# A change to a kernel

A Trainium2 kernel in Tile. Each change is traced through the code before it is run; then its result is given, and at the end why.

## The inputs

From the reference program:

~~~python
D_MODEL = 1024
BATCH = 1
SEQ = 2048
DEPTH = 1
GLA_HEADS = 4
GLA_DK = 64
GLA_DV = 128
GLA_GATE_RANK = 16
GLA_GATE_TAU = 16.0
GLA_CHUNK = 64
GLA_QK = GLA_HEADS * GLA_DK
GLA_V = GLA_HEADS * GLA_DV
ATTN_HEADS = 8
ATTN_HEAD_DIM = 64
ATTN_DIM = ATTN_HEADS * ATTN_HEAD_DIM
DILATED_PAIRS = ((128, 1), (512, 4), (2048, 16))
ATTN_BLOCK = 128
MIX_WIDTH = GLA_V + ATTN_DIM
IN_SPLITS = (GLA_QK, GLA_QK, GLA_V, GLA_V, GLA_GATE_RANK, ATTN_DIM, ATTN_DIM, ATTN_DIM)
IN_WIDTH = sum(IN_SPLITS)
D_FF = 2816
CONV_WIDTH = 3
N_MOD = 6
EPS = 1e-6
kernel_name = "hybrid_gla_dilated_attn_convffn_block"
_drawn_inputs = setup_inputs
def setup_inputs(seed: int = 0) -> dict:
    key = jax.random.key(seed)
    ks = jax.random.split(key, 17)
    f32 = jnp.float32
    L = DEPTH
    def nrm(k, shape, scale):
        return jax.random.normal(k, shape, f32) * scale
    return {
        "x": nrm(ks[0], (BATCH, SEQ, D_MODEL), 1.0),
        "c": nrm(ks[1], (BATCH, D_MODEL), 1.0),
        "w_ada": nrm(ks[2], (L, D_MODEL, N_MOD * D_MODEL), 0.5 * D_MODEL ** -0.5),
        "b_ada": nrm(ks[3], (L, N_MOD * D_MODEL), 0.02),
        "norm1_g": 1.0 + nrm(ks[4], (L, D_MODEL), 0.02),
        "w_in": nrm(ks[5], (L, D_MODEL, IN_WIDTH), D_MODEL ** -0.5),
        "gla_w_gate": nrm(ks[6], (L, GLA_GATE_RANK, GLA_QK), GLA_GATE_RANK ** -0.5),
        "gla_b_gate": nrm(ks[7], (L, GLA_QK), 0.02),
        "gla_norm_g": 1.0 + nrm(ks[8], (L, GLA_DV), 0.02),
        "q_norm_g": 1.0 + nrm(ks[9], (L, ATTN_HEAD_DIM), 0.02),
        "k_norm_g": 1.0 + nrm(ks[10], (L, ATTN_HEAD_DIM), 0.02),
        "w_out": nrm(ks[11], (L, MIX_WIDTH, D_MODEL), MIX_WIDTH ** -0.5),
        "norm2_g": 1.0 + nrm(ks[12], (L, D_MODEL), 0.02),
        "w_up": nrm(ks[13], (L, D_MODEL, 2 * D_FF), D_MODEL ** -0.5),
        "conv_w": nrm(ks[14], (L, CONV_WIDTH, 2 * D_FF), CONV_WIDTH ** -0.5),
        "conv_b": nrm(ks[15], (L, 2 * D_FF), 0.02),
        "w_down": nrm(ks[16], (L, D_FF, D_MODEL), D_FF ** -0.5),
    }
def setup_inputs(seed=0):
    import zlib
    import numpy as np
    out = dict(_drawn_inputs(seed))
    spreads = {}
    factors = {'norm1_g': 8.0,
     'gla_b_gate': 8.0,
     'gla_norm_g': 8.0,
     'q_norm_g': 8.0,
     'k_norm_g': 8.0,
     'norm2_g': 8.0,
     'conv_b': 8.0}
    for name, (base, spread) in spreads.items():
        noise = np.random.default_rng([zlib.crc32(name.encode()), seed]).standard_normal(out[name].shape)
        drawn = base * np.exp(spread * noise) if base else spread * noise
        out[name] = __import__('jax').numpy.asarray(drawn.astype(out[name].dtype))
    for name, factor in factors.items():
        out[name] = (out[name] * factor).astype(out[name].dtype)
    return out
~~~

## The kernel

This version passes the check below. Parts that the changes do not touch are left out, as marked.

~~~python
import math
from contextlib import ExitStack
import numpy as np
import concourse.bass as bass
import concourse.tile as tile
from concourse import mybir
from concourse.masks import make_identity
F32 = mybir.dt.float32
F32R = mybir.dt.float32r
U32 = mybir.dt.uint32
AF = mybir.ActivationFunctionType
ALU = mybir.AluOpType
AX = mybir.AxisListType
PSUM = bass.MemoryType.PSUM
DRAM = bass.MemoryType.DRAM
P = 128
T = 512
NCH = 4
KD = 8
NF = 22
EPS = 1e-6
BIG = 1e30
GATE = 6
FIRST = (0, 1, 2, 3)
ORDER0 = "g0 g1 g2 g3 V0 q0 q1 W0 q2 q3 V1 q4 q5 q6 q7 W1".split()
ORDER = "W0 V0 q0 q1 q2 g0 q3 V1 q4 g1 q5 q6 g2 q7 g3 W1".split()
CONST_COLS = {}
TC = dict(schedule_with_timeline_sim=True)
def const_table():
    cols = {}
# ... lines 31 to 33 left out
    def win(t, d):
        rel = np.concatenate([t[:, None] + P - t[None, :], t[:, None] - t[None, :]], 1).astype(np.float64)
        return np.where((rel >= 0) & (rel <= P), -d * rel, -BIG)
# ... lines 37 to 67 left out
def mask_table():
    p = np.arange(P) % 32
    q = np.arange(32)
    ms = []
    for s in (16, 8, 4, 2, 1):
        same = p[:, None] // (2 * s) == q[None, :] // (2 * s)
        ms.append(same & (p[:, None] % (2 * s) < s) & (q[None, :] % (2 * s) >= s))
    return np.ascontiguousarray(np.concatenate(ms, 1).astype(np.uint32))
CONSTS = const_table()
MASKS = mask_table()
def beside(a, na, b, nb):
    acc = 0.0
    done = object()
    for _ in b:
        acc += na / nb
        while acc >= 1.0:
            acc -= 1.0
            if next(a, done) is done:
                acc = -1e9
    for _ in a:
        pass
def along(a, na, b, nb):
    acc = 0.0
    done = object()
    for _ in b:
        acc += na / nb
        while acc >= 1.0:
            acc -= 1.0
            if next(a, done) is done:
                acc = -1e9
        yield
    for _ in a:
        pass
def chain(*gs):
    for g in gs:
        yield from g
class K:
    def __init__(self, tc, A, ctx):
        self.tc, self.nc, self.A, self.ctx = tc, tc.nc, A, ctx
        pool = lambda name, bufs, **kw: ctx.enter_context(tc.tile_pool(name=name, bufs=bufs, **kw))
# ... lines 108 to 116 left out
        self.at = pool("at", 1)
# ... lines 118 to 121 left out
    def cload(self, name, shape, dt=F32):
        t = self.const.tile(list(shape), dt, name=name + "_sb")
        self.nc.sync.dma_start(t, self.A[name])
        return t
    def C(self, name):
        o, n = CONST_COLS[name]
        return self.ct[:, o:o + n]
    def pa(self, name="psa"):
        return self.psa.tile([P, T], F32, name="psa")
    def pg(self):
        return self.psg.tile([P, T], F32, name="psg")
    def copy(self, out, in_):
        self.evac += 1
        if self.evac % 2:
            self.nc.scalar.copy(out, in_)
        else:
            self.nc.vector.tensor_copy(out, in_)
    def consts(self):
        nc, A = self.nc, self.A
        self.ct = self.const.tile(list(CONSTS.shape), F32, name="consts_sb")
# ... lines 142 to 145 left out
        self.halo = self.const.tile([P, 44, 2], F32, name="halo")
        self.qg = self.cload("q_norm_g", [P, 1])
        self.kg = self.cload("k_norm_g", [P, 1])
        self.qgs = self.const.tile([P, 4], F32, name="qgs")
        nc.vector.tensor_scalar(self.qgs, self.C("qsc"), self.qg[:, 0:1], -0.5, op0=ALU.mult, op1=ALU.mult)
        self.kgs = self.const.tile([P, 1], F32, name="kgs")
        nc.vector.tensor_scalar(self.kgs, self.kg, -0.5, None, op0=ALU.mult)
        self.gw = self.const.tile([17, 256], F32, name="gw")
        nc.sync.dma_start(self.gw[0:16], A["gla_w_gate"])
        nc.sync.dma_start(self.gw[16:17], A["gla_b_gate"])
        self.gB = self.const.tile([P, 4, P], F32, name="gB")
# ... lines 157 to 159 left out
        self.blk = self.const.tile([P, P], F32R, name="blk")
        nc.vector.tensor_copy(self.blk, self.C("blk"))
        self.st = self.const.tile([P, 4, P], F32, name="state")
        nc.vector.memset(self.st, 0.0)
        self.sb = []
        for i in range(2):
            t = self.const.tile([P, 4, P], F32, name=f"sbd{i}")
            nc.vector.memset(t, 0.0)
            self.sb.append(t)
    def scratch(self):
        d = lambda n, s: self.dr.tile(list(s), F32, name=n)
        self.D = []
        for c in range(NCH):
            self.D.append(dict(
                gq=d(f"gq{c}", [2, P, T]), gk=d(f"gk{c}", [2, P, T]), gv=d(f"gv{c}", [T, T]), rg=d(f"rg{c}", [T, T]),
                la=d(f"la{c}", [T, 256]),
                q=d(f"q{c}", [4, P, T]), qn=d(f"qn{c}", [4, P, T]), k=d(f"k{c}", [4, P, T]), kn=d(f"kn{c}", [4, P, T]), k4=d(f"k4{c}", [4, P, T]), v=d(f"v{c}", [4, T, P]),
                y=d(f"y{c}", [8, P, T]), x1=d(f"x1{c}", [8, P, T])))
    def wslot(self, src, n=1024, spare=None):
        nc = self.nc
        raw = self.wraw.tile([P, 1088], F32, name="wraw")
        (nc.gpsimd if self.planned else nc.sync).dma_start(raw[:, :n], src)
        if spare is None:
            hi = self.whi.tile([P, 1088], F32R, name="whi")
            lo = self.wlo.tile([P, 1088], F32R, name="wlo")
        else:
            hi, lo = spare[:, 0:1024], spare[:, 1024:2048]
        nc.scalar.copy(hi[:, :n], raw[:, :n])
        nc.vector.tensor_tensor(lo[:, :n], raw[:, :n], hi[:, :n].bitcast(F32), op=ALU.subtract)
        return hi, lo
    def wblock(self, src, k, m, spare=None):
        hi, lo = self.wslot(src, k * m, spare)
        vh = hi[:, :k * m].rearrange("p (k m) -> p k m", k=k)
        vl = lo[:, :k * m].rearrange("p (k m) -> p k m", k=k)
        return [(vh[:, i], vl[:, i]) for i in range(k)]
# ... lines 195 to 208 left out
        def down(g):
            n = min(4, NF - 4 * g)
            yield from (("w_down", (4 * g + q,), n, 1024 // n) for q in range(n))
        def ffn(c):
            for g in range(6):
                for f in range(4 * g, min(4 * g + 4, NF)):
                    yield from (("w_up", (f + NF * half,), KD, P) for half in range(2))
                if g:
                    yield from down(g - 1)
            if c == NCH - 1:
                yield from down(5)
# ... lines 220 to 228 left out
    def weights(self, name, *idx, ahead=3):
        while len(self.wready) <= self.wpos + ahead and self.wleft:
            n, i, k, m = self.wleft.pop(0)
            self.wready.append(((n, i), self.wblock(self.A[n][i], k, m)))
        key, w = self.wready[self.wpos]
        assert key == (name, idx), (key, name, idx)
        self.wready[self.wpos] = None
        self.wpos += 1
        return w
    def mm3(self, ps, ws, hs, first=True, shared=False):
        nc = self.nc
        n = len(ws)
        for k in range(n):
            (wh, wl), (hh, hl) = ws[k], hs[k]
            nc.tensor.matmul(ps, wh, hh, start=first and k == 0, stop=False, skip_group_check=shared)
            nc.tensor.matmul(ps, wh, hl, start=False, stop=False, skip_group_check=shared)
            self.lastmm = nc.tensor.matmul(ps, wl, hh, start=False, stop=k == n - 1, skip_group_check=shared)
    def ada_setup(self):
        nc, c = self.nc, self.A["c"]
        self.cond = self.const.tile([P, 1024], F32, name="cond")
        nc.sync.dma_start(self.cond, bass.AP(tensor=c.tensor, offset=c.offset, ap=[[0, P], [1, 1024]]))
        self.n1 = self.cload("norm1_g", [P, KD])
        self.n2 = self.cload("norm2_g", [P, KD])
        self.ba = self.cload("b_ada", [P, 48])
        self.ones = self.const.tile([P, P], F32, name="ones")
        nc.vector.memset(self.ones, 1.0 / 1024)
        self.eps = self.const.tile([P, 1], F32, name="eps")
        nc.vector.memset(self.eps, EPS)
        th = self.at.tile([P, 1024], F32, name="big", bufs=4)
        tanh = nc.scalar.activation(th, self.cond, AF.Tanh, scale=0.5)
        pre = nc.scalar.preload_act_table_set("natural_log_exp_and_others")
        self.tc.add_manual_dep(pre.ins, tanh.ins.name, mybir.DependencyInfo(mybir.DependencyClass.Sync, mybir.DependencyReason.DATA))
        nc.vector.scalar_tensor_tensor(self.cond, th, 1.0, self.cond, op0=ALU.add, op1=ALU.mult)
        self.mod = self.const.tile([P, 48], F32, name="mod")
        self.G1 = self.const.tile([P, KD], F32, name="G1")
        self.G2 = self.const.tile([P, KD], F32, name="G2")
    def after(self, inst):
        self.tc.add_manual_dep(inst.ins, self.gate_ins.ins.name, mybir.DependencyInfo(mybir.DependencyClass.Sync, mybir.DependencyReason.DATA))
    def ada(self, b, raws):
        nc = self.nc
        n = 1024 // len(raws)
        for i, raw in enumerate(raws):
            ld = nc.sync.dma_start(raw, self.A["w_ada"][b][:, i * n:(i + 1) * n])
        yield
        m = self.mod[:, b:b + 1]
        for i, raw in enumerate(raws):
            self.last = nc.vector.tensor_tensor_reduce(raw, raw, self.cond[:, i * n:(i + 1) * n], 0.5, m if i else 0.0, ALU.mult, ALU.add, m)
        self.ada_end(b)
    def ada_end(self, b):
        nc = self.nc
        m = self.mod[:, b:b + 1]
        nc.vector.tensor_tensor(m, m, self.ba[:, b:b + 1], op=ALU.add)
        for j, G, g in ((1, self.G1, self.n1), (4, self.G2, self.n2)):
            if b // KD == j:
                k = b % KD
                nc.vector.scalar_tensor_tensor(G[:, k:k + 1], m, 1.0, g[:, k:k + 1], op0=ALU.add, op1=ALU.mult)
    def ada_late(self):
        nc = self.nc
        parts = [(b, j) for i in (2, 4, 3, 5) for b in range(8 * i, 8 * i + KD) for j in range(2)]
        cols = lambda j: slice(j * T, (j + 1) * T)
        raws = []
        for n in range(len(parts) + 2):
            if n < len(parts):
                b, j = parts[n]
                raw = self.gp.tile([P, T], F32, name="wada", tag=("ghi", "glo")[j])
# ... lines 294 to 297 left out
            if n >= 2:
# ... lines 299 to 301 left out
                self.tc.add_manual_dep(t.ins, self.lastmm.ins.name, mybir.DependencyInfo(mybir.DependencyClass.Sync, mybir.DependencyReason.DATA))
# ... lines 303 to 305 left out
    def load_x(self, c):
        xs = []
        for k in range(KD):
            t = self.xp.tile([P, T], F32, name="x")
            self.nc.sync.dma_start(t, self.A["xT"][c, k])
            xs.append(t)
        return xs
    def newton(self, y, v, n):
        nc = self.nc
        t = self.gp.tile([P, T], F32, name="nwt", tag="ghi")[:, :n]
        nc.vector.scalar_tensor_tensor(t, v, self.eps[:, 0:1], y, op0=ALU.add, op1=ALU.mult)
        nc.vector.tensor_tensor(t, t, y, op=ALU.mult)
        nc.vector.scalar_tensor_tensor(y, t, -3.0, y, op0=ALU.add, op1=ALU.mult)
    def norm_stats(self, src, step=False):
        acc = None
        for k in range(KD):
            acc = self.square(acc, src(k))
        return self.norm_end(acc, step)
    def square(self, acc, x, sq=None):
        nc = self.nc
        if sq is None:
            sq = self.tmp.tile([P, T], F32, name="sq", bufs=3)
        nc.scalar.activation(sq, x, AF.Square)
        if acc is None:
            acc = self.tmp.tile([P, T], F32, name="rstd", bufs=2)
            nc.vector.tensor_copy(acc, sq)
        else:
            nc.vector.tensor_tensor(acc, acc, sq, op=ALU.add)
        return acc
    def norm_end(self, acc, step=False):
# ... lines 336 to 338 left out
        rstd = self.tmp.tile([P, T], F32, name="rstd", bufs=2)
        nc.scalar.activation(rstd, ms, AF.Ln, bias=self.eps)
        nc.scalar.activation(rstd, rstd, AF.Exp, scale=-0.5)
        if step:
            t = self.tmp.tile([P, T], F32, name="sq", bufs=3)
# ... lines 344 to 347 left out
        return rstd
    def norm_mod(self, src, rstd, G, sh, keep=False):
        return [self.norm_mod1(src(k), k, rstd, G, sh, keep) for k in range(KD)]
    def norm_mod1(self, x, k, rstd, G, sh, keep=False):
        nc = self.nc
        t = self.tmp.tile([P, T], F32, name="sq", bufs=3) if keep else x
        nc.vector.scalar_tensor_tensor(t, x, G[:, k:k + 1], rstd, op0=ALU.mult, op1=ALU.mult)
        hi = self.hp.tile([P, T], F32R, name="hhi")
        nc.scalar.activation(hi, t, AF.Identity, bias=sh[:, k:k + 1])
        lo = self.hp.tile([P, T], F32R, name="hlo")
        nc.vector.scalar_tensor_tensor(lo, t, sh[:, k:k + 1], hi.bitcast(F32), op0=ALU.add, op1=ALU.subtract)
        return hi, lo
    def proj(self, c, hs, hook=None, done=()):
        nc, A, D = self.nc, self.A, self.D[c]
        put_off = c == NCH - 1
        def stage(tag=None):
            if tag:
                return self.up.tile([P, T], F32, name="stg", tag=tag)
            return self.xp.tile([P, T], F32, name="stg", tag="x")
        def chan(b):
            w = self.weights("w_ch", b)
            ps = self.pg()
            self.mm3(ps, w, hs)
            return ps
        def qk(b):
            ps = done[4 + b] if 4 + b in done else chan(4 + b)
            sq = self.gp.tile([P, T], F32, name="sq", tag="ghi")
            nc.scalar.activation(sq, ps, AF.Square)
            sh, sl = (self.gp.tile([P, T], F32R, name="sqr", tag="glo") for _ in range(2))
# ... lines 377 to 384 left out
            if b == 0:
                pre = nc.scalar.preload_act_table_set("natural_log_exp_and_others")
                self.tc.add_manual_dep(pre.ins, last.ins.name, mybir.DependencyInfo(mybir.DependencyClass.Sync, mybir.DependencyReason.DATA))
# ... lines 388 to 392 left out
            o4 = self.up.tile([P, T], F32, name="o4", tag="y0")
# ... lines 394 to 397 left out
            else:
                nc.vector.tensor_copy(o4.rearrange("p (r m) -> p r m", r=4), o.rearrange("p (m r) -> p r m", r=4))
                nc.sync.dma_start(D["k4"][b % 4], o4)
                o16 = self.up.tile([P, T], F32, name="o16", tag="y1")
# ... lines 402 to 404 left out
        def glaqk(b):
            ps = done[b] if b in done else chan(b)
            s = stage()
            nc.scalar.activation(s, ps, AF.Copy, scale=0.125 if b < 2 else 1.0)
            nc.sync.dma_start(D["gq" if b < 2 else "gk"][b % 2], s)
            yield
        gl = self.at.tile([P, 4, 16], F32, name="gl", bufs=1)
# ... lines 412 to 475 left out
    def gate(self, c, gl):
# ... lines 477 to 479 left out
            nc.tensor.transpose(pt[0:16, s * P:(s + 1) * P], gl[:, s], self.C("id"))
        glr = self.at.tile([P, T], F32, name="glr", tag="pt", bufs=5)
        nc.gpsimd.memset(glr[0:32], 1.0)
        nc.vector.tensor_copy(glr[0:16], pt[0:16])
        for a in range(2):
            ps = self.pa()
            for s in range(2):
                nc.tensor.matmul(ps[:, s * 256:(s + 1) * 256], glr[0:17, (2 * a + s) * P:(2 * a + s + 1) * P], self.gw, start=True, stop=True)
            t = self.at.tile([P, T], F32, name="stage", bufs=2)
            nc.scalar.activation(t, ps, AF.Abs)
            nc.scalar.activation(t, t, AF.Exp, scale=-1.0)
            nc.scalar.activation(t, t, AF.Ln, bias=1.0)
            nc.vector.scalar_tensor_tensor(t, ps, 0.0, t, op0=ALU.min, op1=ALU.subtract)
            nc.sync.dma_start(self.D[c]["la"].rearrange("(a s p) n -> a p s n", a=2, s=2, p=P)[a], t.rearrange("p (s n) -> p s n", s=2))
    def gla(self, c, a):
        nc, D = self.nc, self.D[c]
        t2 = lambda name, bufs=1: self.at.tile([P, T], F32, name=name, tag=name, bufs=bufs)
        big = lambda: self.at.tile([P, 1024], F32, name="big", bufs=4)
        tk = slice(a * 256, a * 256 + 256)
        gt = self.at.tile([P, NCH, T], F32, name="kt", bufs=2)
        gq, gk, b, acc = (gt[:, i] for i in range(4))
        la = t2("s16", 2)
        pr = lambda t: t.rearrange("p (h n) -> p h n", h=2)
        nc.sync.dma_start(pr(la), D["la"].rearrange("(a s p) n -> a p s n", a=2, s=2, p=P)[a])
        nc.sync.dma_start(pr(gq), D["gq"].rearrange("h p n -> p h n")[:, :, tk])
        nc.sync.dma_start(pr(gk), D["gk"].rearrange("h p n -> p h n")[:, :, tk])
        gv, rg = big(), big()
        for t, n in ((gv, "gv"), (rg, "rg")):
            nc.sync.dma_start(t.rearrange("p (s n) -> p s n", s=2), D[n].rearrange("(a s p) n -> a p s n", a=2, s=2, p=P)[a])
        ps = self.pa()
        for h in range(2):
            for s in range(2):
                nc.tensor.matmul(ps[:, h * 256 + s * P:h * 256 + (s + 1) * P], la[:, s * 256 + h * P:s * 256 + (h + 1) * P], self.C("tri"), start=True, stop=True)
        nc.vector.tensor_copy(b, ps)
        yield
        av, a32 = (acc[:, 256 * i:256 * i + 256].rearrange("p (e n q) -> p e n q", e=2, q=32) for i in range(2))
        off = []
        def scores(kh, qh, lvl):
            for e in range(2):
                sp = self.pa()
                R = slice(64 * e, 64 * e + 64)
                m, w = {64: ([0], 64), 32: ([0, 64], 32)}.get(lvl, ([0, 32, 64, 96], 32))
                for n in range(4):
                    for j in m:
                        k0 = n * P + j
                        q0 = k0 + (w if lvl >= 32 else 0)
                        nc.tensor.matmul(sp[j:j + w, n * w:(n + 1) * w], kh[R, k0:k0 + w], qh[R, q0:q0 + w], start=True, stop=True)
                src = sp[:, 0:P].rearrange("p (n q) -> p n q", q=32)
                if lvl == 64:
                    off.append(sp)
                elif lvl == 32:
                    for j in m:
                        nc.scalar.copy(a32[j:j + 32, e], src[j:j + 32])
                elif lvl:
                    i = (16, 8, 4, 2, 1).index(lvl)
                    nc.vector.copy_predicated(av[:, e], self.mk[:, i * 32:(i + 1) * 32][:, None, :].to_broadcast([P, 4, 32]), src)
                else:
                    nc.vector.tensor_tensor(av[:, e], src, self.C("id32")[:, None, :].to_broadcast([P, 4, 32]), op=ALU.mult)
        def prep(s):
            n = T // (2 * s)
            bv = b.rearrange("p (n t) -> p n t", n=n)
            df = t2("pt", 5)
            dv = df.rearrange("p (n t) -> p n t", n=n)
            nc.vector.tensor_tensor(dv, bv, bv[:, :, s - 1:s].to_broadcast([P, n, 2 * s]), op=ALU.subtract)
            nc.scalar.activation(dv[:, :, 0:s], dv[:, :, 0:s], AF.Exp, scale=-1.0)
            nc.scalar.activation(dv[:, :, s:], dv[:, :, s:], AF.Exp)
            qh, kh = t2("pt", 5), t2("pt", 5)
            nc.vector.tensor_tensor(qh, gq, df, op=ALU.mult)
            nc.vector.tensor_tensor(kh, gk, df, op=ALU.mult)
            return kh, qh, s
# ... lines 550 to 575 left out
        ps = self.pa()
        for i in range(4):
            nc.tensor.transpose(ps[:, i * P:(i + 1) * P], el[:, i * P:(i + 1) * P], self.C("id"))
# ... lines 579 to 581 left out
        ss = self.at.tile([P, 2, 4], F32, name="gss", bufs=2)
# ... lines 583 to 605 left out
        nc.scalar.activation(ss, ss, AF.Ln, bias=self.eps, scale=1.0 / P)
# ... lines 607 to 617 left out
                nc.tensor.transpose(ps[:, hd * P:(hd + 1) * P], ys[s][:, hd * P:(hd + 1) * P], self.C("id"))
# ... lines 619 to 622 left out
    def attn(self, c, hp):
        nc, D = self.nc, self.D
        nk = 32 * (c + 1)
        kt = self.at.tile([P, NCH, T], F32, name="kt", bufs=2)
        for i in range(c + 1):
            nc.sync.dma_start(kt[:, i], D[i]["k"][hp])
        qf = self.at.tile([P, T], F32, name="qf", tag="stage", bufs=2)
        nc.sync.dma_start(qf, D[c]["q"][hp])
        qn = self.at.tile([P, T], F32, name="qn", tag="pt", bufs=5)
        nc.sync.dma_start(qn, D[c]["qn"][hp])
        kw = self.at.tile([P, 13 * P], F32, name="kw", tag="kt", bufs=2)
# ... lines 634 to 640 left out
        v1 = self.at.tile([P, 5, P], F32, name="v1", bufs=1)
        for b in range(-1 if c else 0, 4):
            src = (D[c]["v"][hp, b * P:(b + 1) * P] if b >= 0 else D[c - 1]["v"][hp, 3 * P:4 * P])
            nc.sync.dma_start(v1[:, b + 1], src)
        yield
        md = self.at.tile([P, 2, 2, 3, 4], F32, name="md", bufs=2)
        mx, dn = md[:, 0], md[:, 1]
        s16 = [self.at.tile([P, T], F32, name="s16", bufs=2) for _ in range(2)]
        sg = lambda t, r4: t.rearrange("p (j r l) -> p r j l", j=4, r=4)[:, r4]
        s1 = lambda t, b: t.rearrange("p (r l) -> p l r", r=16)[:, 8 * b:8 * b + 8]
        H = [slice(0, 64), slice(64, P)]
        def scores(q, key, z0, bias, outs, g):
            ps = [[self.pa(), self.pa()] for _ in range(2)]
            at = lambda i, hh, z: ps[i // 2][hh][:, i % 2 * 256 + z:(i % 2 + 1) * 256]
            for i in range(4):
                z = z0(i)
                for hh in range(2):
                    nc.tensor.matmul(at(i, hh, z), q[H[hh], i * P:(i + 1) * P], key(H[hh], i, z), start=True, stop=True, skip_group_check=True)
            for i in range(4):
                z = z0(i)
                for hh in range(2):
                    TTR(outs[hh][:, i, z:], at(i, hh, z), bias[:, z:], mx[:, hh, g, i:i + 1])
        TTR = lambda out, i0, i1, acc: nc.vector.tensor_tensor_reduce(out, i0, i1, 1.0, -3.0e38, ALU.add, ALU.max, acc)
        def soft(t, hh, g, i, lo, hi):
            h = 2 * hp + hh
            nc.scalar.activation(t[:, lo:hi], t[:, lo:hi], AF.Exp, bias=nm[:, hh, g, i:i + 1], scale=2.0 ** -(h + 1), accum_out=dn[:, hh, g, i:i + 1])
        nm = self.at.tile([P, 2, 3, 4], F32, name="nm", bufs=2)
        slp = self.C("slp")[:, 24 * hp:24 * hp + 24].rearrange("p (a g i) -> p a g i", a=2, g=3)
        def turn(n, b0, part, to):
            for hh in range(2):
                ps = self.pa()
                for i in range(b0, 4):
                    nc.tensor.transpose(ps[:n, i * P:(i + 1) * P], part(S[hh], i), self.C("id"))
                self.copy(to(S[hh]), ps[:n, b0 * P:].rearrange("p (r n) -> p r n", n=P))
        def exps(g, part):
            nc.vector.scalar_tensor_tensor(nm[:, :, g], mx[:, :, g], -1.0, slp[:, :, g], op0=ALU.mult, op1=ALU.mult)
            for hh in range(2):
                for i in range(4):
                    soft(*part(hh, i))
        for hh in range(2):
            R = slice(64 * hh, 64 * hh + 64)
            ps = self.pa()
            for r4 in range(4):
                for j in range(4):
                    r = 4 * j + r4
                    nc.tensor.matmul(ps[32 * j:32 * j + 32, r4 * nk:(r4 + 1) * nk], qf[R, 32 * (4 * r4 + j):32 * (4 * r4 + j) + 32], kt[R, 0:c + 1, 32 * r:32 * r + 32], start=True, stop=True, skip_group_check=True)
            for r4 in range(4):
                TTR(s16[hh][:, r4 * nk:(r4 + 1) * nk], ps[:, r4 * nk:(r4 + 1) * nk], self.C("b16")[:, P - nk:P], mx[:, hh, 0, r4:r4 + 1])
        v16 = self.at.tile([P, 16, P], F32, name="v16", tag="kt", bufs=2)
        for i in range(c + 1):
            nc.sync.dma_start(v16[32 * i:32 * i + 32], D[i]["v"][hp].rearrange("(l r) n -> l r n", r=16))
        yield
        s4 = [self.at.tile([P, 4, 256], F32, name="big", bufs=4) for _ in range(2)]
        sn = [self.at.tile([P, 4, 256], F32, name="big", bufs=4) for _ in range(2)]
        z4 = lambda i: 0 if c else P
        z1 = lambda i: 0 if (c or i) else P
        scores(qf, lambda R, r, z: k4[R, r].rearrange("p w m -> p (w m)")[:, z:], z4, self.C("b4"), s4, 1)
        exps(0, lambda hh, i: (s16[hh], hh, 0, i, i * nk, (i + 1) * nk))
        yield
        scores(qn, lambda R, b, z: k1[R, b * P + z:b * P + 256], z1, self.C("b1"), sn, 2)
        exps(1, lambda hh, i: (s4[hh][:, i], hh, 1, i, z4(i), 256))
        S = [(s16[hh], s4[hh], sn[hh]) for hh in range(2)]
        v4 = self.at.tile([P, 2, 4, P], F32, name="v4", bufs=1)
        for w in range(2 if c else 1):
            nc.sync.dma_start(v4[:, 1 - w], D[c - w]["v"][hp].rearrange("(m r) n -> m r n", r=4))
        yield
        exps(2, lambda hh, i: (sn[hh][:, i], hh, 2, i, z1(i), 256))
        mv = md.rearrange("p q h g r -> p (q h) g r")[:, :, 2]
        x4 = [P, 4, 4, 4]
        xm = self.at.tile(x4, F32, name="xm", bufs=2)
        nc.vector.tensor_tensor(xm, mv[:, :, None, :].to_broadcast(x4), self.C("s1")[:, None, :, None].to_broadcast(x4), op=ALU.mult)
        yield
        ps = self.pa()
        nc.tensor.matmul(ps[:, 0:64], self.C("x1"), xm.rearrange("p a r b -> p (a r b)"), start=True, stop=True)
        xm = self.at.tile(x4, F32, name="xm", bufs=2)
        nc.vector.tensor_tensor(xm, ps[:, 0:64].rearrange("p (a r b) -> p a r b", r=4, b=4), self.C("s4")[:, None, None, :].to_broadcast(x4), op=ALU.mult)
        nc.vector.tensor_reduce(mv, xm, AX.X, ALU.add)
        M = self.at.tile([P, 2, 4], F32, name="M", bufs=2)
        nc.vector.tensor_reduce(M, mx.rearrange("p h g r -> p h r g"), AX.X, ALU.max)
        f = self.at.tile([P, 2, 3, 4], F32, name="f", bufs=2)
        nc.vector.tensor_tensor(f, mx, M[:, :, None, :].to_broadcast([P, 2, 3, 4]), op=ALU.subtract)
        nc.vector.tensor_tensor(f, f, slp, op=ALU.mult)
        nc.scalar.activation(f, f, AF.Exp)
        nc.vector.tensor_tensor(dn, dn, f, op=ALU.mult)
        nc.vector.tensor_reduce(M, dn.rearrange("p h g r -> p h r g"), AX.X, ALU.add)
        nc.vector.reciprocal(M, M)
        nc.vector.tensor_tensor(f, f, M[:, :, None, :].to_broadcast([P, 2, 3, 4]), op=ALU.mult)
        x2 = [P, 2, 4, 4]
        xm = self.at.tile(x4, F32, name="xm", bufs=2)[:, 0:2]
        nc.vector.tensor_tensor(xm, f[:, :, 2][:, :, None, :].to_broadcast(x2), self.C("s4")[:, None, :, None].to_broadcast(x2), op=ALU.mult)
        for hh in range(2):
            for i in range(4):
                z = 0 if c else P
                nc.vector.tensor_scalar(s4[hh][:, i, z:], s4[hh][:, i, z:], f[:, hh, 1, i:i + 1], None, op0=ALU.mult)
        turn(nk, 0, lambda t, i: t[0][:, i * nk:(i + 1) * nk], lambda t: t[0][:nk].rearrange("p (r n) -> p r n", n=P))
        yield
        ps = self.pa()
        nc.tensor.matmul(ps[:, 0:32], self.C("x4"), xm.rearrange("p a b r -> p (a b r)"), start=True, stop=True)
        xm = self.at.tile(x4, F32, name="xm", bufs=2)[:, 0:2]
        nc.vector.tensor_tensor(xm, ps[:, 0:32].rearrange("p (a b r) -> p a b r", b=4, r=4), self.C("s1")[:, None, None, :].to_broadcast(x2), op=ALU.mult)
        nc.vector.tensor_reduce(f[:, :, 2], xm, AX.X, ALU.add)
        for hh in range(2):
            for i in range(4):
                z = 0 if (c or i) else P
                nc.vector.tensor_scalar(sn[hh][:, i, z:], sn[hh][:, i, z:], f[:, hh, 2, i:i + 1], None, op0=ALU.mult)
        def weigh(out, g):
            t = self.at.tile([P, T], F32, name="pt", tag="pt", bufs=5)
            v = lambda t: t.rearrange("p (r h n) -> p r h n", r=4, h=2)
            nc.vector.tensor_tensor(v(t), v(out), f[:, :, g].rearrange("p h r -> p r h")[:, :, :, None].to_broadcast([P, 4, 2, 64]), op=ALU.mult)
            return t
        cols = lambda r4, hh: slice((2 * r4 + hh) * 64, (2 * r4 + hh + 1) * 64)
        for z in (P, 0) if c else (P,):
            turn(P, 0, lambda t, i: t[1][:, i, z:z + P], lambda t: t[1][:, :, z:z + P])
        yield
        for z in (P, 0):
            b0 = 0 if (c or z) else 1
            turn(P, b0, lambda t, i: t[2][:, i, z:z + P], lambda t: t[2][:, b0:, z:z + P])
        yield
        O16 = self.pa()
        for hh in range(2):
            for r4 in range(4):
                for j in range(4):
                    nc.tensor.matmul(O16[32 * j:32 * j + 32, cols(r4, hh)], S[hh][0][:nk, r4 * P + 32 * j:r4 * P + 32 * j + 32], v16[:nk, 4 * j + r4, H[hh]], start=True, stop=True, skip_group_check=True)
        O = [self.pa(), self.pa()]
        first = [[True, True], [True, True]]
        def add(m, hh, out, lhsT, rhs):
            nc.tensor.matmul(out, lhsT, rhs, start=first[m][hh], stop=False, skip_group_check=True)
            first[m][hh] = False
        part4 = lambda m, z, n: slice(0, n) if m != z // P or not c else (slice(n // 2, n) if z else slice(0, n // 2))
        part1 = lambda m, z, n: slice(0, n) if m != z // P else (slice(n // 2, n) if z else slice(0, n // 2))
        for z in (P, 0) if c else (P,):
            for r4 in range(4):
                for m in range(2):
                    B, l = slice(64 * m, 64 * m + 64), part4(m, z, 32)
                    for hh in range(2):
                        add(m, hh, sg(O[m][H[hh]], r4)[:, :, l], v4[B, z // P, r4, H[hh]], S[hh][1][B, r4, z:z + P].rearrange("p (j l) -> p j l", j=4)[:, :, l])
        for z in (P, 0):
            for b in range(0 if (c or z) else 1, 4):
                for m in range(2):
                    B, l = slice(64 * m, 64 * m + 64), part1(m, z, 8)
                    for hh in range(2):
                        add(m, hh, s1(O[m][H[hh]], b)[:, l], v1[B, b + z // P, H[hh]], S[hh][2][B, b, z:z + P].rearrange("p (l r) -> p l r", l=8)[:, l])
        acc = weigh(O16, 0)
        yield
        O16 = self.pa()
        for r4 in range(4):
            nc.tensor.transpose(O16[:, r4 * P:(r4 + 1) * P], acc[:, r4 * P:(r4 + 1) * P], self.C("id"))
        st = self.at.tile([P, T], F32, name="stage", bufs=2)
        nc.scalar.copy(st.rearrange("p (l j r) -> p r j l", j=4, r=4), O16.rearrange("p (r j l) -> p r j l", r=4, j=4))
        for o in O:
            nc.vector.tensor_tensor(st.rearrange("p (l r) -> p r l", r=16), o.rearrange("p (r l) -> p r l", r=16), st.rearrange("p (l r) -> p r l", r=16), op=ALU.add)
        nc.sync.dma_start(D[c]["y"][4 + hp], st)
        yield
    def mix(self, c):
        for a in range(2):
            yield from self.gla(c, a)
        for hp in range(4):
            yield from self.attn(c, hp)
    def outproj(self, c):
        nc, A = self.nc, self.A
        hs = []
        for k in range(KD):
            t = self.tmp.tile([P, T], F32, name="sq", bufs=3)
            nc.sync.dma_start(t, self.D[c]["y"][k])
            if c or k > 5:
                hi, lo = (self.hp.tile([P, T], F32R, name=n) for n in ("hhi", "hlo"))
            elif k == 5:
                hi, lo = (self.up.tile([P, T], F32R, name=n, tag=n) for n in ("y0", "y1"))
            else:
                hi, lo = (self.gp.tile([P, T], F32R, name=n, tag=n) for n in ("ghi", "glo"))
# ... lines 811 to 823 left out
    def ffn(self, c):
# ... lines 825 to 828 left out
        for gi, grp in enumerate(groups + [None]):
            gs = []
            if grp is not None:
                for f in grp:
                    ys = []
                    for half in range(2):
# ... lines 835 to 837 left out
                        y = self.up.tile([P, T], F32, name=f"y{half}")
# ... lines 839 to 848 left out
                    th = self.up.tile([P, T], F32, name="th", bufs=1)
# ... lines 850 to 852 left out
                    ghi = self.gp.tile([P, T], F32R, name="ghi", tag="ghi")
                    nc.scalar.copy(ghi, ys[1])
                    glo = self.gp.tile([P, T], F32R, name="glo", tag="glo")
# ... lines 856 to 864 left out
    def down(self, c, gj, pgs):
        nc, A = self.nc, self.A
        n = len(pgs)
        cols = 1024 // n
        defer = c < NCH - 1
        for q in range(1024 // cols):
            w = self.weights("w_down", gj * 4 + q)
            for cc in range(cols // P):
# ... lines 873 to 875 left out
                if gj == 5 and defer:
                    x1 = self.up.tile([P, T], F32, name="x1", tag=f"y{cb % 2}")
# ... lines 878 to 886 left out
    def run(self):
        self.ada_setup()
        self.scratch()
        self.x1, self.h2, self.tail = {}, {}, ()
        self.planned = False
        xs = self.load_x(0)
        rstd = {0: self.norm_stats(lambda k: xs[k])}
        h0, ws, done = [], {}, {b: self.pg() for b in FIRST}
        spare = self.at.tile([P, 2048], F32R, name="w0", tag="kt", bufs=2)
        ring = self.at.tile([P, 2048], F32, name="ring", tag="kt", bufs=2)
        for k in range(KD):
            big = [self.at.tile([P, 1024], F32, name="wada", tag="big", bufs=4)]
            pair = [self.gp.tile([P, T], F32, name="wada", tag=t) for t in ("ghi", "glo")] if k < 5 else [ring[:, k % 2 * 1024:k % 2 * 1024 + 1024]]
            gs = [self.ada(KD + k, big), self.ada(k, pair)]
            for g in gs:
                next(g)
# ... lines 903 to 914 left out
        def src(c):
            def f(k):
                t = self.tmp.tile([P, T], F32, name="sq", bufs=3)
                ld = self.nc.sync.dma_start(t, self.A["xT"][c, k])
                if c == 1:
                    self.after(ld)
                return t
            return f
# ... lines 923 to 925 left out
        def begin(c):
            hs.append(self.norm_mod(src(c), rstd[c], self.G1, self.mod[:, 0:8]))
        def proj(c):
            yield from self.proj(c, hs.pop(), (lambda: begin(c + 1)) if c < 3 else None, () if c else done)
        def stats(c):
            acc = None
            xs = [src(c)(0)]
            yield
            for k in range(KD):
                if k + 1 < KD:
                    xs.append(src(c)(k + 1))
                yield
                acc = self.square(acc, xs[k], xs[k])
            yield
            rstd[c] = self.norm_end(acc)
            yield
        def ahead(c):
            return along(stats(c), 11, proj(c - 1), 18)
        gemm = along(self.ada_late(), 66, chain(ahead(1), ahead(2), ahead(3), proj(3)), 94)
        for _ in range(27):
# ... lines 946 to 950 left out
        for _ in chain(self.outproj(3), self.ffn(3)):
            pass
def pack_blocks(w, cols):
    Kk, N = w.shape
    return w.reshape(Kk // P, P, N // cols, cols).transpose(2, 1, 0, 3).reshape(N // cols, P, (Kk // P) * cols)
def pack_down(w):
    out = []
    for g in range(6):
        n = 4 if g < 5 else 2
        out.append(pack_blocks(w[g * 512:g * 512 + n * P], 1024 // n))
    return np.concatenate(out)
def pack_tok(x):
    return x.T.reshape(KD, P, NCH, T).transpose(2, 0, 1, 3)
def colv(v):
    return v.reshape(-1, P).T
# ... lines 966 to 984 left out
def kernel(**inputs):
# ... lines 986 to 989 left out
    A = {n: nc.dram_tensor(f"in_{n}_dram", a.shape, mybir.dt.from_np(a.dtype), kind="ExternalInput").ap() for n, a in arrs.items()}
    A["outT"] = nc.dram_tensor("out_0_dram", (NCH, KD, P, T), F32, kind="ExternalOutput").ap()
# ... lines 992 to 998 left out
~~~

## The check

Each version is built for the chip and then run in the instruction-level simulator with its race detector on. The run must end, and the outputs must be finite and agree with the reference within bounds. A version can fail by a data race, a semaphore race, a deadlock, NaN or inf, wrong values, a read of memory that it has not written, or a refusal by the build. The simulator fills memory that was never written with NaN and refuses most reads of bytes that still belong to an earlier tile. Tile gives a tile its slot at its first write; tiles of one tag take their slots in the order in which the code first writes them, while other ready work may be reordered; a deadlock over slots is found when the kernel is built. The race detector takes semaphore waits and drains, with what follows from them, as order. Queue order serves between TensorE's matmuls and transposes, except in the row-tile case below; on another engine it does not order a compute instruction's write after an earlier compute instruction's read, whatever the distance. It also counts as data races, when nothing orders them, two engines on one PSUM bank and 32-partition quadrant, reads included; two matmuls from different row tiles of one tiling mode into one bank and quadrant; and two Pool instructions in which different Q7 cores both read or both write the same 16 partitions, the cores being counted from each operand's start partition. A wait on an engine's compute instruction covers its earlier compute instructions. Most reads of SBUF or PSUM bytes last written under another tensor's name are refused, padding included.

## Change 1, to the kernel above

~~~diff
--- before.py
+++ after.py
@@ -254,7 +254,7 @@
         nc.vector.memset(self.ones, 1.0 / 1024)
         self.eps = self.const.tile([P, 1], F32, name="eps")
         nc.vector.memset(self.eps, EPS)
-        th = self.at.tile([P, 1024], F32, name="big", bufs=4)
+        th = self.at.tile([P, 1024], F32, name="s16", bufs=1)
         tanh = nc.scalar.activation(th, self.cond, AF.Tanh, scale=0.5)
         pre = nc.scalar.preload_act_table_set("natural_log_exp_and_others")
         self.tc.add_manual_dep(pre.ins, tanh.ins.name, mybir.DependencyInfo(mybir.DependencyClass.Sync, mybir.DependencyReason.DATA))
@@ -494,16 +494,16 @@
     def gla(self, c, a):
         nc, D = self.nc, self.D[c]
         t2 = lambda name, bufs=1: self.at.tile([P, T], F32, name=name, tag=name, bufs=bufs)
-        big = lambda: self.at.tile([P, 1024], F32, name="big", bufs=4)
         tk = slice(a * 256, a * 256 + 256)
         gt = self.at.tile([P, NCH, T], F32, name="kt", bufs=2)
         gq, gk, b, acc = (gt[:, i] for i in range(4))
-        la = t2("s16", 2)
+        la = self.at.tile([P, 1024], F32, name="s16", bufs=1)[:, 0:T]
         pr = lambda t: t.rearrange("p (h n) -> p h n", h=2)
         nc.sync.dma_start(pr(la), D["la"].rearrange("(a s p) n -> a p s n", a=2, s=2, p=P)[a])
         nc.sync.dma_start(pr(gq), D["gq"].rearrange("h p n -> p h n")[:, :, tk])
         nc.sync.dma_start(pr(gk), D["gk"].rearrange("h p n -> p h n")[:, :, tk])
-        gv, rg = big(), big()
+        big = self.at.tile([P, 2048], F32, name="big", bufs=2)
+        gv, rg = big[:, 0:1024], big[:, 1024:2048]
         for t, n in ((gv, "gv"), (rg, "rg")):
             nc.sync.dma_start(t.rearrange("p (s n) -> p s n", s=2), D[n].rearrange("(a s p) n -> a p s n", a=2, s=2, p=P)[a])
         ps = self.pa()
@@ -645,7 +645,8 @@
         yield
         md = self.at.tile([P, 2, 2, 3, 4], F32, name="md", bufs=2)
         mx, dn = md[:, 0], md[:, 1]
-        s16 = [self.at.tile([P, T], F32, name="s16", bufs=2) for _ in range(2)]
+        s16 = self.at.tile([P, 2, T], F32, name="s16", bufs=1)
+        s16b = s16[:, :, 0:4 * nk].rearrange("p h (i n) -> p h i n", i=4)
         sg = lambda t, r4: t.rearrange("p (j r l) -> p r j l", j=4, r=4)[:, r4]
         s1 = lambda t, b: t.rearrange("p (r l) -> p l r", r=16)[:, 8 * b:8 * b + 8]
         H = [slice(0, 64), slice(64, P)]
@@ -659,7 +660,7 @@
             for i in range(4):
                 z = z0(i)
                 for hh in range(2):
-                    TTR(outs[hh][:, i, z:], at(i, hh, z), bias[:, z:], mx[:, hh, g, i:i + 1])
+                    TTR(outs[:, hh, i, z:], at(i, hh, z), bias[:, z:], mx[:, hh, g, i:i + 1])
         TTR = lambda out, i0, i1, acc: nc.vector.tensor_tensor_reduce(out, i0, i1, 1.0, -3.0e38, ALU.add, ALU.max, acc)
         def soft(t, hh, g, i, lo, hi):
             h = 2 * hp + hh
@@ -667,11 +668,14 @@
         nm = self.at.tile([P, 2, 3, 4], F32, name="nm", bufs=2)
         slp = self.C("slp")[:, 24 * hp:24 * hp + 24].rearrange("p (a g i) -> p a g i", a=2, g=3)
         def turn(n, b0, part, to):
-            for hh in range(2):
-                ps = self.pa()
-                for i in range(b0, 4):
-                    nc.tensor.transpose(ps[:n, i * P:(i + 1) * P], part(S[hh], i), self.C("id"))
-                self.copy(to(S[hh]), ps[:n, b0 * P:].rearrange("p (r n) -> p r n", n=P))
+            ps = [self.pa(), self.pa()]
+            for i in range(b0, 4):
+                for hh in range(2):
+                    for m in range(2):
+                        B = slice(64 * m, 64 * m + 64)
+                        nc.tensor.transpose(ps[m][:n, (4 * hh + i) * 64:(4 * hh + i + 1) * 64], part[B, hh, i], self.C("id")[B, B])
+            for m in range(2):
+                self.copy(to[:n, :, b0:, 64 * m:64 * m + 64], ps[m][:n].rearrange("p (h i q) -> p h i q", h=2, i=4)[:, :, b0:])
         def exps(g, part):
             nc.vector.scalar_tensor_tensor(nm[:, :, g], mx[:, :, g], -1.0, slp[:, :, g], op0=ALU.mult, op1=ALU.mult)
             for hh in range(2):
@@ -685,26 +689,25 @@
                     r = 4 * j + r4
                     nc.tensor.matmul(ps[32 * j:32 * j + 32, r4 * nk:(r4 + 1) * nk], qf[R, 32 * (4 * r4 + j):32 * (4 * r4 + j) + 32], kt[R, 0:c + 1, 32 * r:32 * r + 32], start=True, stop=True, skip_group_check=True)
             for r4 in range(4):
-                TTR(s16[hh][:, r4 * nk:(r4 + 1) * nk], ps[:, r4 * nk:(r4 + 1) * nk], self.C("b16")[:, P - nk:P], mx[:, hh, 0, r4:r4 + 1])
+                TTR(s16b[:, hh, r4], ps[:, r4 * nk:(r4 + 1) * nk], self.C("b16")[:, P - nk:P], mx[:, hh, 0, r4:r4 + 1])
         v16 = self.at.tile([P, 16, P], F32, name="v16", tag="kt", bufs=2)
         for i in range(c + 1):
             nc.sync.dma_start(v16[32 * i:32 * i + 32], D[i]["v"][hp].rearrange("(l r) n -> l r n", r=16))
         yield
-        s4 = [self.at.tile([P, 4, 256], F32, name="big", bufs=4) for _ in range(2)]
-        sn = [self.at.tile([P, 4, 256], F32, name="big", bufs=4) for _ in range(2)]
+        s4 = self.at.tile([P, 2, 4, 256], F32, name="big", bufs=2)
+        sn = self.at.tile([P, 2, 4, 256], F32, name="big", bufs=2)
         z4 = lambda i: 0 if c else P
         z1 = lambda i: 0 if (c or i) else P
         scores(qf, lambda R, r, z: k4[R, r].rearrange("p w m -> p (w m)")[:, z:], z4, self.C("b4"), s4, 1)
-        exps(0, lambda hh, i: (s16[hh], hh, 0, i, i * nk, (i + 1) * nk))
+        exps(0, lambda hh, i: (s16b[:, hh, i], hh, 0, i, 0, nk))
         yield
         scores(qn, lambda R, b, z: k1[R, b * P + z:b * P + 256], z1, self.C("b1"), sn, 2)
-        exps(1, lambda hh, i: (s4[hh][:, i], hh, 1, i, z4(i), 256))
-        S = [(s16[hh], s4[hh], sn[hh]) for hh in range(2)]
+        exps(1, lambda hh, i: (s4[:, hh, i], hh, 1, i, z4(i), 256))
         v4 = self.at.tile([P, 2, 4, P], F32, name="v4", bufs=1)
         for w in range(2 if c else 1):
             nc.sync.dma_start(v4[:, 1 - w], D[c - w]["v"][hp].rearrange("(m r) n -> m r n", r=4))
         yield
-        exps(2, lambda hh, i: (sn[hh][:, i], hh, 2, i, z1(i), 256))
+        exps(2, lambda hh, i: (sn[:, hh, i], hh, 2, i, z1(i), 256))
         mv = md.rearrange("p q h g r -> p (q h) g r")[:, :, 2]
         x4 = [P, 4, 4, 4]
         xm = self.at.tile(x4, F32, name="xm", bufs=2)
@@ -731,8 +734,8 @@
         for hh in range(2):
             for i in range(4):
                 z = 0 if c else P
-                nc.vector.tensor_scalar(s4[hh][:, i, z:], s4[hh][:, i, z:], f[:, hh, 1, i:i + 1], None, op0=ALU.mult)
-        turn(nk, 0, lambda t, i: t[0][:, i * nk:(i + 1) * nk], lambda t: t[0][:nk].rearrange("p (r n) -> p r n", n=P))
+                nc.vector.tensor_scalar(s4[:, hh, i, z:], s4[:, hh, i, z:], f[:, hh, 1, i:i + 1], None, op0=ALU.mult)
+        turn(nk, 0, s16b, s16.rearrange("p h (i q) -> p h i q", i=4))
         yield
         ps = self.pa()
         nc.tensor.matmul(ps[:, 0:32], self.C("x4"), xm.rearrange("p a b r -> p (a b r)"), start=True, stop=True)
@@ -742,7 +745,7 @@
         for hh in range(2):
             for i in range(4):
                 z = 0 if (c or i) else P
-                nc.vector.tensor_scalar(sn[hh][:, i, z:], sn[hh][:, i, z:], f[:, hh, 2, i:i + 1], None, op0=ALU.mult)
+                nc.vector.tensor_scalar(sn[:, hh, i, z:], sn[:, hh, i, z:], f[:, hh, 2, i:i + 1], None, op0=ALU.mult)
         def weigh(out, g):
             t = self.at.tile([P, T], F32, name="pt", tag="pt", bufs=5)
             v = lambda t: t.rearrange("p (r h n) -> p r h n", r=4, h=2)
@@ -750,36 +753,29 @@
             return t
         cols = lambda r4, hh: slice((2 * r4 + hh) * 64, (2 * r4 + hh + 1) * 64)
         for z in (P, 0) if c else (P,):
-            turn(P, 0, lambda t, i: t[1][:, i, z:z + P], lambda t: t[1][:, :, z:z + P])
+            turn(P, 0, s4[:, :, :, z:z + P], s4[:, :, :, z:z + P])
         yield
         for z in (P, 0):
-            b0 = 0 if (c or z) else 1
-            turn(P, b0, lambda t, i: t[2][:, i, z:z + P], lambda t: t[2][:, b0:, z:z + P])
+            turn(P, 0 if (c or z) else 1, sn[:, :, :, z:z + P], sn[:, :, :, z:z + P])
         yield
         O16 = self.pa()
         for hh in range(2):
             for r4 in range(4):
                 for j in range(4):
-                    nc.tensor.matmul(O16[32 * j:32 * j + 32, cols(r4, hh)], S[hh][0][:nk, r4 * P + 32 * j:r4 * P + 32 * j + 32], v16[:nk, 4 * j + r4, H[hh]], start=True, stop=True, skip_group_check=True)
-        O = [self.pa(), self.pa()]
-        first = [[True, True], [True, True]]
-        def add(m, hh, out, lhsT, rhs):
-            nc.tensor.matmul(out, lhsT, rhs, start=first[m][hh], stop=False, skip_group_check=True)
-            first[m][hh] = False
-        part4 = lambda m, z, n: slice(0, n) if m != z // P or not c else (slice(n // 2, n) if z else slice(0, n // 2))
-        part1 = lambda m, z, n: slice(0, n) if m != z // P else (slice(n // 2, n) if z else slice(0, n // 2))
+                    nc.tensor.matmul(O16[32 * j:32 * j + 32, cols(r4, hh)], s16[:nk, hh, r4 * P + 32 * j:r4 * P + 32 * j + 32], v16[:nk, 4 * j + r4, H[hh]], start=True, stop=True, skip_group_check=True)
+        O = self.pa()
+        first = [True, True]
+        def add(hh, out, lhsT, rhs):
+            nc.tensor.matmul(out, lhsT, rhs, start=first[hh], stop=False, skip_group_check=True)
+            first[hh] = False
         for z in (P, 0) if c else (P,):
             for r4 in range(4):
-                for m in range(2):
-                    B, l = slice(64 * m, 64 * m + 64), part4(m, z, 32)
-                    for hh in range(2):
-                        add(m, hh, sg(O[m][H[hh]], r4)[:, :, l], v4[B, z // P, r4, H[hh]], S[hh][1][B, r4, z:z + P].rearrange("p (j l) -> p j l", j=4)[:, :, l])
+                for hh in range(2):
+                    add(hh, sg(O[H[hh]], r4), v4[:, z // P, r4, H[hh]], s4[:, hh, r4, z:z + P])
         for z in (P, 0):
             for b in range(0 if (c or z) else 1, 4):
-                for m in range(2):
-                    B, l = slice(64 * m, 64 * m + 64), part1(m, z, 8)
-                    for hh in range(2):
-                        add(m, hh, s1(O[m][H[hh]], b)[:, l], v1[B, b + z // P, H[hh]], S[hh][2][B, b, z:z + P].rearrange("p (l r) -> p l r", l=8)[:, l])
+                for hh in range(2):
+                    add(hh, s1(O[H[hh]], b), v1[:, b + z // P, H[hh]], sn[:, hh, b, z:z + P])
         acc = weigh(O16, 0)
         yield
         O16 = self.pa()
@@ -787,8 +783,7 @@
             nc.tensor.transpose(O16[:, r4 * P:(r4 + 1) * P], acc[:, r4 * P:(r4 + 1) * P], self.C("id"))
         st = self.at.tile([P, T], F32, name="stage", bufs=2)
         nc.scalar.copy(st.rearrange("p (l j r) -> p r j l", j=4, r=4), O16.rearrange("p (r j l) -> p r j l", r=4, j=4))
-        for o in O:
-            nc.vector.tensor_tensor(st.rearrange("p (l r) -> p r l", r=16), o.rearrange("p (r l) -> p r l", r=16), st.rearrange("p (l r) -> p r l", r=16), op=ALU.add)
+        nc.vector.tensor_tensor(st.rearrange("p (l r) -> p r l", r=16), O.rearrange("p (r l) -> p r l", r=16), st.rearrange("p (l r) -> p r l", r=16), op=ALU.add)
         nc.sync.dma_start(D[c]["y"][4 + hp], st)
         yield
     def mix(self, c):
@@ -894,8 +889,9 @@
         h0, ws, done = [], {}, {b: self.pg() for b in FIRST}
         spare = self.at.tile([P, 2048], F32R, name="w0", tag="kt", bufs=2)
         ring = self.at.tile([P, 2048], F32, name="ring", tag="kt", bufs=2)
+        bigs = [self.at.tile([P, 2048], F32, name="wada", tag="big", bufs=2) for _ in range(2)]
         for k in range(KD):
-            big = [self.at.tile([P, 1024], F32, name="wada", tag="big", bufs=4)]
+            big = [bigs[k % 4 // 2][:, k % 2 * 1024:k % 2 * 1024 + 1024]]
             pair = [self.gp.tile([P, T], F32, name="wada", tag=t) for t in ("ghi", "glo")] if k < 5 else [ring[:, k % 2 * 1024:k % 2 * 1024 + 1024]]
             gs = [self.ada(KD + k, big), self.ada(k, pair)]
             for g in gs:
~~~

### Trace

**1. Hunks.**
- `ada_setup`: `th` [P,1024] moves from tag `big` to tag `s16`, bufs 1.
- `gla`: `la` is the first 512 columns of a [P,1024] `s16` tile; `gv`, `rg` are halves of one [P,2048] `big` tile, bufs 2.
- `attn`: `s16` is one [P,2,T] tile with view `s16b`; `scores` and the first `TTR` index the head inside the tile.
- `turn`: two PSUM tiles, transposes of 64 partitions, two copies that each span both heads.
- `s4`, `sn`: one [P,2,4,256] `big` tile each; `exps` and the scalings are re-indexed; `S` goes.
- PV stage: one bank `O`, contraction over 128 partitions, `part4`/`part1` dropped, one final add.
- `run`: `bigs`, two [P,2048] `big` tiles, sliced by `k`.

**2. Space and tags.** `big` was 4 × 4096 B and is 2 × 8192 B. `s16` was 2 × 2048 B and is 1 × 4096 B. Totals per partition are equal. Do all users of a tag agree on `bufs`? The printed users of `big` (`gla`, `s4`, `sn`, `bigs`) say 2, and those of `s16` (`th`, `la`, `s16`) say 1. The lambda `big` is deleted and the name now holds a tile; lines 550 to 617 of `gla` and 412 to 475 of `proj` are left out, so other uses cannot be checked.

**3. Slots of `s16`.** First writes come in the order `th`, `la` (a=0), `la` (a=1), `s16` (hp=0..3), then the next chunk. `th` is last read by the `scalar_tensor_tensor` into `self.cond`, which needs no other `s16` tile. The printed readers of `la` are the four `tri` matmuls, which read columns 0..511, the ones the DMA wrote. `s16` of head pair hp is released after the `O16` matmuls, and these need nothing from hp+1. Each holder can finish alone, so one slot only serialises.

**4. Slots of `big`.** `bigs[k % 4 // 2]` with half `k % 2`: k=0,1 use tile 0, k=2,3 tile 1, k=4 returns to tile 0 columns 0..1023, k=7 uses tile 1 columns 1024..2047. The DMA at k=4 overwrites bytes that the `tensor_tensor_reduce` of k=0 read and wrote in the same tile, a dependency Tile records, provided the left-out lines 903 to 914 finish `ada` inside the trip. Both tiles are released before `gla` needs one. `gla` holds one slot and `attn` holds two, `s4` and `sn`, and `mix` chains them without overlap in code order. No cycle appears.

**5. Shapes in `turn`.** For c=0, nk=32: `part[B, hh, i]` is [64, 32], the output `ps[m][:32, (4*hh+i)*64 : +64]` is [32, 64], and `id[B, B]` is a 64×64 identity starting at the same partition as the input. The last block, hh=1, i=3, ends at column 512, exactly one bank. For c=3, nk=128, the output is [128, 64]. Output element `ps[m][key, h, i, q]` is score (query 64m+q, head h, block i, key), and the copy puts it at `to[key, h, i, 64m+q]`, the layout that the old code produced. With b0=1 both the transposes and the copies skip i=0, so no unwritten PSUM column is read.

**6. Row tiles.** The Trainium skill, "PSUM — Partial Sum Buffer", states that different row tiles may not write one bank at the same time. Here m=0 (rows 0..63) writes only `ps[0]` and m=1 (rows 64..127) only `ps[1]`, two live tiles in two banks. The index `ps[m]` closes the question within a call.

**7. In-place hazard in `turn`.** The copy for m=0 writes `to[:n, :, :, 0:64]` on all n partitions, including partitions 64..127 that the m=1 transposes read. Does it destroy input? All sixteen transposes precede both copies in code order, so each copy is a write after those reads of the same tile, and Tile places a wait on them. For `s16` with nk=32 the source columns are 0..127 per head and the destination 0..511 on partitions 0..31; the `O16` matmuls read `s16[:nk, hh, r4*P+32*j : +32]`, all written by the two copies. The copies alternate between ScalarE and VectorE, read different banks and write disjoint columns.

**8. PSUM slots.** `turn` now holds two `psa` tiles together, since neither copy can run before all transposes are issued. `scores` already holds four live tiles, whose matmuls all precede the first `TTR`, so the pool has at least four unless those waits resolve earlier: `ps[0][*]` are complete after i=1 and their `TTR`s could free them. The old PV stage kept `O16`, `O[0]`, `O[1]`, with both `O` live until the final adds while the second `O16` was written, so at least three. The new stage needs two, and `turn` needs two.

**9. Accumulation into `O`.** `first[hh]` sets `start` once per head. Head 0 writes partitions 0..63 (quadrants 0,1), head 1 partitions 64..127 (quadrants 2,3). The same PSUM page states that the start flag clears the written-bits of the bank only on the quadrants written, and that later matmuls overwrite where the bit is clear. For z=P, r4=0..3, `sg` covers columns j·128+r4·32+l: r4=0 starts, r4=1..3 overwrite, and all 512 columns are set. For c>0 the z=0 pass adds; the `s1` passes add at columns r·16+8b..8b+7.

**10. A range in `s1`.** `rearrange("p (r l) -> p l r", r=16)` on 512 columns gives l=32, so step 9 is corrected: the columns are r·32+8b..8b+7, and b=3 ends at l=31. The output has 8×16 = 128 elements in (l, r) order, matching the 128 columns of `sn[:, hh, b, z:z+P]`, which the old code viewed as (l=8, r). The `sg` output is 4×32 in (j, l) order, matching too. All these matmuls use rows 0..127, one row tile.

**11. Dropping `part4`/`part1`.** These skipped half of the queries for m == z//P: later keys against earlier queries in the current block, and oldest keys against later queries in the previous block. The new matmuls include them. Are the entries written and zero? `TTR` writes `z:256` in full, and `win` gives `-BIG` where `rel` is outside 0..128. With scale at least 2^-8 the exponent is about −4e27, so `Exp` returns 0. For key ≥64, query <64 in the current block rel<0; for key <64, query ≥64 in the previous block rel>128 (minimum 64+128−63 = 129). How `b4` and `b1` are built is left out. The added products are 0 × finite v.

**12. Unwritten operands at c=0.** The `s4` loop runs z=P only, reading `v4[:, 1]`, loaded by w=0. The `sn` loop at z=0 starts at b=1 and reads `v1[:, 1..3]`; `v1[:, 0]` and `sn[:, hh, 0, 0:P]` stay unread. At c=3 every slice is loaded.

**13. Weighing.** No fault follows from the printed lines. The riskiest new access is the in-place copy over partitions that the other row tile's transposes read, closed by the `for m` copy loop standing after all transposes. Open points lie in left-out users of `big` and in the builder accepting 64-row transposes and a flat moving operand. The forecast is a pass.

Verdict before the run: it passes the check (chance of passing: 77 in 100).

### Result

The version passed the check. It also gave the right result on a Trainium2 chip.

## Why change 1 passed

A near version failed with a data race:

~~~text
PsumBankConflict: PSUM bank conflict (core 0): PE WRITE(psa_4585) and the earlier PE WRITE(psa_4585) both use PSUM bank 6, partitions 0-31, and nothing orders them: the earlier instruction is PE instruction #2309 and engine PE is only synchronized with PE instructions through #2281. PSUM collision: two Tensor Engine matmuls from different row tiles (stationary operands at SBUF partitions 0 and 64, tiling mode 64x128) write the same PSUM bank quadrant (partitions 0-31 and 0-31) without ordering. The PE array runs different row tiles of one tiling mode concurrently; on trn2 this is NRT error 1004 (PSUM_COLLISION) at 4 or more fp32 columns per matmul and silently wrong sums at 1-2 columns.
[cut]
~~~

From that version to this one (the hunks that bear on the fault; 11 others are left out):

~~~diff
--- before.py
+++ after.py
@@ -668,11 +669,12 @@
         slp = self.C("slp")[:, 24 * hp:24 * hp + 24].rearrange("p (a g i) -> p a g i", a=2, g=3)
         def turn(n, b0, part, to):
-            for hh in range(2):
-                ps = self.pa()
-                for i in range(b0, 4):
+            ps = [self.pa(), self.pa()]
+            for i in range(b0, 4):
+                for hh in range(2):
                     for m in range(2):
                         B = slice(64 * m, 64 * m + 64)
-                        nc.tensor.transpose(ps[:n, i * P + 64 * m:i * P + 64 * m + 64], part(S[hh], i)[B], self.C("id")[B, B])
-                self.copy(to(S[hh]), ps[:n, b0 * P:].rearrange("p (r n) -> p r n", n=P))
+                        nc.tensor.transpose(ps[m][:n, (4 * hh + i) * 64:(4 * hh + i + 1) * 64], part[B, hh, i], self.C("id")[B, B])
+            for m in range(2):
+                self.copy(to[:n, :, b0:, 64 * m:64 * m + 64], ps[m][:n].rearrange("p (h i q) -> p h i q", h=2, i=4)[:, :, b0:])
         def exps(g, part):
             nc.vector.scalar_tensor_tensor(nm[:, :, g], mx[:, :, g], -1.0, slp[:, :, g], op0=ALU.mult, op1=ALU.mult)
~~~

The riskiest place is `turn`, whose transposes now take 64 partitions each: `part[B, hh, i]` with `B = slice(64 * m, 64 * m + 64)`, two row tiles. The deciding rule comes from the Trainium skill, "PSUM — Partial Sum Buffer": different row tiles must not write one bank and quadrant at the same time, and software has to keep them apart. The message states the same rule.

The near version allocated one `ps = self.pa()` per head and wrote both halves into it with `ps[:n, i * P + 64 * m:i * P + 64 * m + 64]`. The columns are disjoint, but the bank and partitions are shared. The message reports two TensorE writes to `psa_4585`, bank 6, partitions 0-31, from operands at SBUF partitions 0 and 64. These are likely the m=0 and m=1 transposes of `turn(nk, 0, ...)` at c=0, where nk=32.

This version holds `ps = [self.pa(), self.pa()]` and writes `ps[m]`, one bank per row tile. Heads and blocks share the bank by column, `(4 * hh + i) * 64`, ending at 512. Each copy then needs both heads, hence the merged tiles. The copies follow all transposes in the code, so the in-place writes wait for the reads of the bytes they overwrite. The original `turn` was safe because each transpose spanned all 128 partitions, one row tile.

The trace in hindsight. Step 6 decided it: `ps[m]` gives each row tile its own bank. Step 13 ranked the in-place copy higher; the near run failed on the bank.

False steps:
- Step 7, "All sixteen transposes": with b0=1 there are 3×2×2 = 12.
- Step 7, "including partitions 64..127": in `turn(nk, ...)` at c=0 and c=1 each copy writes only partitions 0..31 or 0..63, so there the m=0 copy overwrites nothing that the m=1 transposes read, and step 8's "neither copy can run before all transposes are issued" does not follow from the bytes.
- Step 9, "r·16+8b": the columns are r·32+8b..8b+7, as step 10 corrected.
- Step 11, "skipped half of the queries for m == z//P": `part4` skipped none at c=0 (`or not c`).

Steps 2 and 4 rested on left-out lines of `gla`, `proj` and `run`, step 11 on the left-out `b4` and `b1`. The result settles these for the checked inputs, and shows that the build accepts 64-partition transposes and the flat moving operand.

To carry over. When a change splits a transpose or matmul into operands that start at partitions 0 and 64, check that the PSUM tile is indexed by that half. Disjoint columns of a one-bank tile, written on the same partitions, still share the bank and quadrant.
